# A change to a kernel

A Trainium2 kernel in raw Bass. Each change is traced through the code before it is run; then its result is given, and at the end why.

## The inputs

From the reference program:

~~~python
D_MODEL = 1024
BATCH = 1
SEQ = 512
DEPTH = 2
DEC_BATCH = 8
DEC_SEQ = 16
PAST_LEN = 512
CHUNK = 64
N_A_LAYERS = max(1, DEPTH // 2)
N_B_LAYERS = DEPTH - N_A_LAYERS
RMS_EPS = 1e-6
FFN_DIM = 2816
FFN_RES = 0.5
MLA_HEADS = 16
MLA_Q_LORA = 384
MLA_KV_LORA = 256
MLA_NOPE = 64
MLA_ROPE = 32
MLA_V = 64
ROPE_BASE = 10000.0
Q_BLOCK = 128
SWA_HEADS = 16
SWA_KV_HEADS = 4
SWA_HEAD_DIM = 64
SWA_REP = SWA_HEADS // SWA_KV_HEADS
WINDOW = 128
WINDOW_CHUNKS = WINDOW // CHUNK
N_BUCKETS = 32
MAX_DISTANCE = 128
NEG_INF = -1e30
kernel_name = "yoco_mla_swa_sink_macaron_step"
~~~

The reference program's inputs, by name, type and shape:

~~~text
x_prompt: float32 [1, 512, 1024]
x_sample: float32 [8, 16, 1024]
cache_mla_latent: float32 [1, 8, 512, 256]
cache_mla_krope: float32 [1, 8, 512, 32]
cache_swa_k: float32 [8, 128, 4, 64]
cache_swa_v: float32 [8, 128, 4, 64]
ffn_norm1: float32 [2, 1024]
ffn1_w_gate: float32 [2, 1024, 2816]
ffn1_w_up: float32 [2, 1024, 2816]
ffn1_w_down: float32 [2, 2816, 1024]
mix_norm: float32 [2, 1024]
ffn_norm2: float32 [2, 1024]
ffn2_w_gate: float32 [2, 1024, 2816]
ffn2_w_up: float32 [2, 1024, 2816]
ffn2_w_down: float32 [2, 2816, 1024]
mla_w_dq: float32 [1, 1024, 384]
mla_q_norm: float32 [1, 384]
mla_w_uq: float32 [1, 384, 1536]
mla_w_dkv: float32 [1, 1024, 288]
mla_kv_norm: float32 [1, 256]
mla_w_uk: float32 [1, 256, 16, 64]
mla_w_uv: float32 [1, 256, 16, 64]
mla_w_o: float32 [1, 1024, 1024]
kv_norm: float32 [1024]
w_kv_shared: float32 [1024, 512]
swa_w_q: float32 [1, 1024, 1024]
swa_sinks: float32 [1, 16]
swa_w_o: float32 [1, 1024, 1024]
rel_bias: float32 [32, 16]
final_norm: float32 [1024]
~~~

## The kernel

This version passes the check below. Parts that the changes do not touch are left out, as marked.

~~~python
import math
from contextlib import ExitStack
import numpy as np
import concourse.bass as bass
from concourse import mybir
F32 = mybir.dt.float32
F32R = mybir.dt.float32r
ALU = mybir.AluOpType
ACT = mybir.ActivationFunctionType
AX = mybir.AxisListType
P = 128
D = 1024
SEQ = 512
NB = 8
SQ = 16
T = SEQ + NB * SQ
PAST = 512
F = 2816
CHUNK = 64
EPS = 1e-6
NH = 16
QL, KL, NOPE, ROPE, VD = 384, 256, 64, 32, 64
KVH, REP, HD = 4, 4, 64
# ... lines 24 to 30 left out
QKD = NOPE + ROPE
# ... lines 32 to 61 left out
EPS_COL = SINKS_COL + KVH
CONST_COLS = 96
# ... lines 64 to 76 left out
for _name, _k in (("ffn0", FFN_OUT), ("wo", N_OUT), ("ffn1", FFN_OUT), ("ffn2", FFN_OUT),
                  ("swao", N_OUT), ("ffn3", FFN_OUT), ("end", 0)):
    OUT_BASE[_name] = _n
    _n += _k
PROJ_BASE, _n = {}, 0
for _name, _k in (("lat", 6), ("dq", 6), ("uk", 8), ("uv", 8), ("uq", 24), ("ukT", 16), ("uvs", 16),
                  ("kv", 8), ("swaq", 16), ("end", 0)):
    PROJ_BASE[_name] = _n
    _n += _k
PROJ_USED = {"lat": [6], "dq": [6], "uk": [8], "uv": [8], "uq": [12, 24], "ukT": [16], "uvs": [16],
             "kv": [6, 8], "swaq": [6, 12, 16]}
OUT_USED = [6, 12, 16]
BY_UNIT = [(d, h) for ds in ((0, 1, 2), (3, 4, 5), (6, 7)) for h in range(2) for d in ds]
STG = 3
# ... lines 91 to 96 left out
def lot(i, n):
    return slice(i * n, (i + 1) * n)
def program(nc, a, ctx):
    sb = lambda name, cols, dt=F32: ctx.enter_context(nc.sbuf_tensor(name, [P, cols], dt))
    sem = lambda name: ctx.enter_context(nc.semaphore(name))
# ... lines 102 to 106 left out
    consts = sb("consts", CONST_COLS)
# ... lines 108 to 110 left out
    xs = sb("xs", DT * T)
    kvt = sb("kvt", 4 * T)
    spare = sb("spare", 4208)
    split = sb("split", 2 * DT * T, F32R)
    acts = sb("acts", 2 * 4 * T, F32R)
    x = xs[:, :].rearrange("p (d t) -> p d t", t=T)
    kv = kvt[:, :].rearrange("p (m t) -> p m t", t=T)
    sp_hi, sp_lo = (split[:, lot(i, DT * T)].rearrange("p (d t) -> p d t", t=T) for i in range(2))
    act_hi, act_lo = (acts[:, lot(i, 4 * T)].rearrange("p (f t) -> p f t", t=T) for i in range(2))
    rstd, std, acc = (work[:, lot(i, T)] for i in range(3))
# ... lines 121 to 123 left out
    eps, eps_q = consts[:, EPS_COL:EPS_COL + 1], consts[:, EPS_COL + 1:EPS_COL + 2]
    latf = spare[:, 0:2 * T].rearrange("p (m t) -> p m t", t=T)
    krf = spare[0:ROPE, 2 * T:3 * T]
    rope_cos, rope_sin = spare[:, 3 * T:4 * T], spare[:, 4 * T:5 * T]
# ... lines 128 to 134 stand in the diff
    cq_hi, cq_lo = (split[:, lot(i, 3 * T)].rearrange("p (m t) -> p m t", t=T) for i in range(2))
    qlat = xs[:, 0:4096].rearrange("p (c b n) -> p c b n", c=2, b=NB)
    qrs = kvt[0:ROPE, 0:2048].rearrange("p (b n) -> p b n", b=NB)
    c_latT = work[:, 0:4 * LKEYS].rearrange("p (s c k) -> p s c k", s=2, c=2)
    c_krT = [work[0:ROPE, 4 * LKEYS:5 * LKEYS], spare[0:ROPE, 3488:3488 + LKEYS]]
    c_lat = work[:, 5 * LKEYS:5 * LKEYS + 2048].rearrange("p (s k c) -> p s k c", s=2, k=4)
    s_p = spare[:, 1920:1920 + 2 * LKEYS].rearrange("p (s k) -> p s k", s=2)
    s_few = [kvt[0:SQ, 2048:2560], spare[0:SQ, 2976:3488]]
    s_pt = xs[:, 4096:5120].rearrange("p (k n) -> p k n", k=4)
    s_stat = spare[:, 4016:4032].rearrange("p (s k) -> p s k", s=2)
    ol_hi = acts[:, 0:4096].rearrange("p (c h t) -> p c h t", c=2, h=NH)
    ol_lo = split[:, 0:DT * T].rearrange("p (d t) -> p d t", t=T)[:, :, 0:SEQ].rearrange("p d (j t) -> p d j t", t=P)
# ... lines 147 to 150 left out
    p_pt = kvt[:, 0:1536].rearrange("p (s t) -> p s t", s=3)
    p_stat = spare[:, 4032:4048].rearrange("p (s k) -> p s k", s=4)
    wq_p = xs[:, 0:4096].rearrange("p (g n r q) -> p g n r q", g=2, n=8, r=REP)
    wq_s = xs[:, 4096:5120].rearrange("p (g b r q) -> p g b r q", g=2, b=NB, r=REP)
# ... lines 155 to 162 left out
    w_vn = spare[0:SQ, 3696:4208]
    psa = ctx.enter_context(nc.psum_tensor("psa", [P, 4, 512], F32))
    psb = ctx.enter_context(nc.psum_tensor("psb", [P, 4, 512], F32))
    consts_in, bias_out, parked, x_back, tables_in, rope_in, ident_in = (sem(s) for s in (
        "consts_in", "bias_out", "parked", "x_back", "tables_in", "rope_in", "ident_in"))
    x_in = [sem(f"x_in{h}") for h in range(2)]
    landed = [sem(f"w_landed{i}") for i in range(RAW_SLOTS)]
# ... lines 170 to 175 stand in the diff
    out_mm, x_upd, stored, kr_stored = (sem(s) for s in ("out_mm", "x_upd", "stored", "kr_stored"))
    y_done = [sem(f"y_done{h}") for h in range(2)]
    proj_mm, proj_out = sem("proj_mm"), sem("proj_out")
    m_sq, m_sum, m_std, m_rstd = (sem(s) for s in ("m_sq", "m_sum", "m_std", "m_rstd"))
    lat_fin, lat_hid, lat_split, cq_hid, cq_split, qs_hid, qs_split, roped, uv_hid = (sem(s) for s in (
        "lat_fin", "lat_hid", "lat_split", "cq_hid", "cq_split", "qs_hid", "qs_split", "roped", "uv_hid"))
    stg_out = [sem(f"stg_out{i}") for i in range(STG)]
    qrs_in = sem("qrs_in")
    ck_in, cv_in = ([sem(f"{n}_in{i}") for i in range(2)] for n in ("ck", "cv"))
    s_new = sem("s_new")
    s_mm, s_stats, s_exp, s_nrm, s_tr, s_ptd, s_fewd, s_pv, s_olat = (sem(s) for s in (
        "s_mm", "s_stats", "s_exp", "s_nrm", "s_tr", "s_ptd", "s_fewd", "s_pv", "s_olat"))
    qk_in, v_in = [sem(f"qk_in{i}") for i in range(2)], [sem(f"v_in{i}") for i in range(2)]
    kr_in = sem("kr_in")
    a_mm, a_stats, a_exp, a_nrm, a_tr, a_ptd, a_pv, a_hid, a_out = (sem(s) for s in (
        "a_mm", "a_stats", "a_exp", "a_nrm", "a_tr", "a_ptd", "a_pv", "a_hid", "a_out"))
    v_tr, v_out, wb_in, wk_in, wk_new = (sem(s) for s in ("v_tr", "v_out", "wb_in", "wk_in", "wk_new"))
    wk_ins = [sem(f"wk_in{i}") for i in range(2)]
    b_hid, b_sink = sem("b_hid"), sem("b_sink")
    b_mm, b_s, b_stats, b_exp, b_nrm, b_tr, b_ptd, b_pv, b_out, b_vn = (sem(s) for s in (
# ... lines 196 to 204 left out
    def used(u, j):
# ... lines 206 to 211 left out
        if name in ("wo", "swao"):
            return out_mm, OUT_BASE[name] + OUT_USED[k]
        return proj_mm, PROJ_BASE[name] + PROJ_USED[name][k]
    def load_piece(sp, u, j, it=None):
        p = FIRST_PIECE[u] + j
        if p >= RAW_SLOTS:
            sp.wait_ge(w_lo, at(it, 12, p - RAW_SLOTS + 1))
        n = PIECES[u][j] * P
        src = a["w"][p, :, 0:n] if it is None else a["w"][bass.ds(it * 12 + p, 1), :, :].rearrange("o p n -> p (o n)")
        sp.dma_start(raw[:, (p % RAW_SLOTS) * PIECE:(p % RAW_SLOTS) * PIECE + n], src).then_inc(landed[p % RAW_SLOTS], 16)
    def load_unit(sp, u, it=None):
        for j in range(len(PIECES[u])):
            load_piece(sp, u, j, it)
    def split_hi(act, u, j, it=None):
        p = FIRST_PIECE[u] + j
        act.wait_ge(landed[p % RAW_SLOTS], at(it, 48, 16 * (p // RAW_SLOTS + 1)))
        back = 2 if j < 2 else 4
        users = [v for v in range(u - back, -1, -back) if j < len(PIECES[v])]
        if users:
            s, v = used(users[0], j)
            if it is not None:
                name = UNITS[u][0] if UNITS[u][0].startswith("ffn") else UNITS[u - 1][0]
                k = u - UNIT_OF[name][0]
                s, v = (gu_mm, GU * int(name[3]) + 2 * (k - 1)) if j < 2 else (
                    out_mm, OUT_BASE[name] + N_OUT * ((k - 4) // 2 + 1))
            act.wait_ge(s, at(it, 8 if j < 2 else 32, v))
        n = PIECES[u][j] * P
        nc.scalar.activation(slots(u, j)[0][:, 0:n], raw[:, (p % RAW_SLOTS) * PIECE:(p % RAW_SLOTS) * PIECE + n],
                             ACT.Copy).then_inc(w_hi, 1)
    def split_lo(pool, u, j, it=None):
        p = FIRST_PIECE[u] + j
        pool.wait_ge(w_hi, at(it, 12, p + 1))
        n = PIECES[u][j] * P
        hi, lo = slots(u, j)
        nc.gpsimd.tensor_tensor(lo[:, 0:n], raw[:, (p % RAW_SLOTS) * PIECE:(p % RAW_SLOTS) * PIECE + n],
                                hi[:, 0:n].bitcast(F32), ALU.subtract).then_inc(w_lo, 1)
    def split_hi_unit(act, u):
        for j in range(len(PIECES[u])):
            split_hi(act, u, j)
    def split_lo_unit(pool, u, it=None):
        for j in range(len(PIECES[u])):
            split_lo(pool, u, j, it)
# ... lines 254 to 257 left out
    def x_ready(eng, s, i):
# ... lines 259 to 268 left out
        elif s == 4:
            if i == 0:
                eng.wait_ge(proj_mm, PROJ_BASE["kv"] + 8)
        else:
            eng.wait_ge(x_upd, OUT_BASE[{1: "ffn0", 3: "ffn1", 5: "ffn2", 7: "ffn3"}[s]] + FFN_OUT - N_OUT + i + 1)
    def norm_hi(act, s, i):
        d, h = ORDER[i]
        x_ready(act, s, i)
        nc.scalar.activation(sp_hi[:, d, half(h)], x[:, d, half(h)], ACT.Copy,
                             scale=consts[:, DT * s + d:DT * s + d + 1]).then_inc(n_hi, 1)
# ... lines 279 to 299 left out
    def act_norm_ahead(act, s, u):
        for i in range(4):
            norm_hi(act, s, i)
        if s == 0:
            split_hi(act, 0, 0)
            split_hi(act, 0, 1)
# ... lines 306 to 308 left out
        if s == 0:
            split_hi(act, 0, 2)
        split_hi(act, u + 1, 0)
        norm_hi(act, s, 12)
        norm_hi(act, s, 13)
        split_hi(act, u + 1, 1)
# ... lines 315 to 317 left out
    def dve_norm(dve, s, i):
# ... lines 319 to 321 left out
        nc.vector.scalar_tensor_tensor(out=sp_lo[:, d, half(h)], in0=x[:, d, half(h)],
                                       scalar=consts[:, DT * s + d:DT * s + d + 1],
# ... lines 324 to 337 left out
            norm_add(pool, s, i)
    def sum_bank(s, h):
        return psa[:, h, 0:HT] if s == N_FINAL else psb[:, h, 0:HT]
# ... lines 341 to 346 stand in the diff
        nc.scalar.activation(std[:, half(h)], sum_bank(s, h), ACT.Sqrt, bias=eps, scale=1.0 / D).then_inc(n_std, 1)
    def dve_rstd(dve, s, h):
        r = SUM_OF[s]
        dve.wait_ge(n_std, 2 * r + h + 1)
        nc.vector.reciprocal(rstd[:, half(h)], std[:, half(h)]).then_inc(n_rstd, 1)
    def pe_gate_up(pe, i, it, off, h, bank_free=None):
# ... lines 353 to 507 left out
    def pe_bank(pe, name, g, entry):
# ... lines 509 to 512 left out
        elif n >= 4:
            pe.wait_ge(proj_out, n - 3)
        return n % 4
    def act_squares(act, src, m, name):
        for h in range(2):
            for k in range(m):
                act.wait_ge(proj_out, PROJ_BASE[name] + 2 * k + h + 1)
# ... lines 520 to 526 left out
    def act_m_std(act, n, bank, first, e=eps, over=1.0):
        act.wait_ge(*first)
        for h in range(2):
            act.wait_ge(m_sum, first_sum(bank) + h + 1)
            nc.scalar.activation(std[:, half(h)], psb[:, bank + h, 0:HT], ACT.Sqrt, bias=e, scale=over / n).then_inc(m_std, 1)
    def first_sum(bank):
        return 0 if bank == 2 else 2
    def dve_m_rstd(dve, dst, first):
        for h in range(2):
            dve.wait_ge(m_std, first + h + 1)
            nc.vector.reciprocal(dst[:, half(h)], std[:, half(h)]).then_inc(m_rstd, 1)
        dve.wait_ge(m_rstd, first + 2)
    U = lambda name, k=0: UNIT_OF[name][k]
    def pe_latent_proj(pe):
        for name in ("lat", "dq"):
            pe_weights(pe, U(name))
            for g in range(6):
# ... lines 544 to 551 left out
                if name == "lat" and m == 0:
                    pe.wait_ge(x_upd, OUT_BASE["wo"])
# ... lines 554 to 558 left out
        for g in range(8):
            bank = pe_bank(pe, "uk", g, None)
            for k in range(2):
                last = mm3(psa[:, bank, :], tiles(U("uk"), k * 8 + g), (lat_hi[:, k, :], lat_lo[:, k, :]), k == 0, k == 1)
# ... lines 563 to 566 left out
        pe_weights(pe, U("uv"))
        for g in range(8):
            kt, e = g // 2, g % 2
            bank = pe_bank(pe, "uv", g, None)
            for k in range(2):
                hi, lo = tiles(U("uv"), k * 8 + e * 4, 4)
                last = mm3(psa[:, bank, :], (lat_hi[:, k, lot(kt, P)], lat_lo[:, k, lot(kt, P)]), (hi, lo), k == 0, k == 1)
            last.then_inc(proj_mm, 1)
        for g in range(24):
            m, h = g // 2, g % 2
            if g % 12 == 0:
                pe_weights(pe, U("uq", g // 12))
            pe.wait_ge(cq_split, 3)
            bank = pe_bank(pe, "uq", g, None)
            for k in range(3):
                last = mm3(psa[:, bank, 0:HT], tiles(U("uq", m // 6), (m % 6) * 3 + k), (cq_hi[:, k, half(h)], cq_lo[:, k, half(h)]),
                           k == 0, k == 2)
            last.then_inc(proj_mm, 1)
        pe_weights(pe, U("ukT"))
        for g in range(NH):
            p, e = g // 2, g % 2
            rows = slice(NOPE * e, NOPE * (e + 1))
            bank = pe_bank(pe, "ukT", g, None)
            pe.wait_ge(qs_split, p + 1)
            for ct in range(2):
                hi, lo = tiles(U("ukT"), 2 * p + ct)
                last = mm3(psa[:, bank, lot(ct, P)], (hi[rows, :], lo[rows, :]), (qs_hi[rows, p, :], qs_lo[rows, p, :]), True, True)
            last.then_inc(proj_mm, 1)
    def act_latent_proj(act):
        act_std(act, N_MLA, 0)
        act_std(act, N_MLA, 1)
        split_hi_unit(act, U("dq"))
        act_squares(act, latf, 2, "lat")
        act_m_std(act, KL, 2, (n_rstd, 2 * (SUM_OF[N_MLA] + 1)))
        split_hi_unit(act, U("uk"))
        for m in range(2):
            act.wait_ge(lat_fin, 2 * m + 2)
            nc.scalar.activation(lat_hi[:, m, :], latf[:, m, 0:SEQ], ACT.Copy).then_inc(lat_hid, 1)
        split_hi_unit(act, U("uv"))
        act.wait_ge(m_sum, 2)
        act_squares(act, cq, 3, "dq")
        act_m_std(act, QL, 0, (m_rstd, 2), eps_q, S_SCALE ** -2)
        act.wait_ge(proj_mm, PROJ_BASE["uk"])
        for m in range(3):
            nc.scalar.activation(cq_hi[:, m, :], cq[:, m, :], ACT.Copy,
                                 scale=consts[:, GQ_COL + m:GQ_COL + m + 1]).then_inc(cq_hid, 1)
        for u in UNIT_OF["uq"]:
            split_hi_unit(act, u)
        for m in range(8):
            act.wait_ge(proj_out, PROJ_BASE["uq"] + 2 * m + 2)
# ... lines 617 to 625 stand in the diff
        if j >= STG:
            eng.wait_ge(stg_out[j % STG], 16 * (j // STG))
        return stg[j % STG]
    def dve_latent_proj(dve):
        for h in range(2):
            dve_rstd(dve, N_MLA, h)
        dve.wait_ge(n_rstd, 2 * (SUM_OF[N_MLA] + 1))
        def scaled(name, g, dst, scale, rows=P):
            n = PROJ_BASE[name] + g
            dve.wait_ge(proj_mm, n + 1)
            nc.vector.tensor_tensor(dst, psa[0:rows, n % 4, 0:HT], scale[0:rows, half(g % 2)], ALU.mult).then_inc(proj_out, 1)
        dve.wait_ge(bias_out, 16)
        for g in range(6):
            m, h = g // 2, g % 2
            scaled("lat", g, latf[:, m, half(h)] if m < 2 else krf[:, half(h)], rstd, P if m < 2 else ROPE)
        dve.wait_ge(rope_in, 32)
        dve.wait_ge(proj_out, PROJ_BASE["dq"])
# ... lines 643 to 648 stand in the diff
                nc.vector.scalar_tensor_tensor(out=latf[:, m, half(h)], in0=latf[:, m, half(h)],
                                               scalar=consts[:, GKV_COL + m:GKV_COL + m + 1], in1=r_kv[:, half(h)],
                                               op0=ALU.mult, op1=ALU.mult).then_inc(lat_fin, 1)
        for g in range(2, 6):
            scaled("dq", g, cq[:, g // 2, half(g % 2)], rstd)
        for m in range(2):
            dve.wait_ge(lat_hid, m + 1)
            nc.vector.tensor_tensor(lat_lo[:, m, :], latf[:, m, 0:SEQ], lat_hi[:, m, :].bitcast(F32), ALU.subtract).then_inc(lat_split, 1)
        dve.wait_ge(parked, 16)
        def staged_copy(name, g, j):
            n = PROJ_BASE[name] + g
            dve.wait_ge(proj_mm, n + 1)
            dst = stage_slot(dve, j)
            nc.vector.tensor_copy(dst[:, 0:SEQ], psa[:, n % 4, :]).then_inc(proj_out, 1)
        for g in range(8):
            staged_copy("uk", g, g)
        dve_m_rstd(dve, r_q, 2)
        for m in range(3):
            dve.wait_ge(cq_hid, m + 1)
            nc.vector.scalar_tensor_tensor(out=cq_lo[:, m, :], in0=cq[:, m, :], scalar=consts[:, GQ_COL + m:GQ_COL + m + 1],
                                           in1=cq_hi[:, m, :].bitcast(F32), op0=ALU.mult, op1=ALU.subtract).then_inc(cq_split, 1)
        for g in range(8):
            staged_copy("uv", g, 8 + g)
        for m in range(12):
            dst = stage_slot(dve, 16 + m)
            for h in range(2):
                scaled("uq", 2 * m + h, dst[:, half(h)], r_q)
            if m < 8:
                dve.wait_ge(qs_hid, m + 1)
                nc.vector.tensor_tensor(qs_lo[:, m, :], dst[:, SEQ:T], qs_hi[:, m, :].bitcast(F32), ALU.subtract).then_inc(qs_split, 1)
# ... lines 679 to 684 stand in the diff
            nc.vector.tensor_copy(qlat[:, :, :, lot(g, SQ)],
                                  psa[:, n % 4, 0:2 * P].rearrange("p (c b q) -> p c b q", c=2, b=NB)).then_inc(proj_out, 1)
    def dve_rope(dve, t, rows, k):
        base = 4 * k
# ... lines 689 to 694 stand in the diff
        nc.vector.tensor_tensor(tt, tt, rope_sin[0:rows, :], ALU.mult).then_inc(roped, 1)
        dve.wait_ge(roped, base + 3)
        nc.vector.tensor_tensor(t, t, tt, ALU.add).then_inc(roped, 1)
    def pe_sampled(pe):
        def scores(t):
            b, m, s = t // 2, t % 2, (t // 2) % 2
            if m == 0:
                pe.wait_ge(ck_in[s], 32 * (b // 2 + 1))
                pe.wait_ge(s_new, 2 * (b + 1))
            if t >= 2:
# ... lines 705 to 711 stand in the diff
            for c in range(2):
                keys, out = lot(c, LKEYS // 2), psa[:, 2 * (t % 2) + c, 0:LKEYS // 2]
                for ct in range(2):
                    nc.tensor.matmul(out, qlat[:, ct, b, rows], c_latT[:, s, ct, keys], start=ct == 0, stop=False)
                last = nc.tensor.matmul(out, qrs[:, b, rows], c_krT[s][:, keys], start=False, stop=True)
            last.then_inc(s_mm, 1)
        def turn(t):
# ... lines 719 to 722 left out
            few = psb[0:SQ, 2, :]
            if m:
                for ct in range(2):
                    nc.tensor.transpose(few[:, (2 + ct) * P:(3 + ct) * P], latf[:, ct, SEQ + b * SQ:SEQ + (b + 1) * SQ], ident[:, :])
            nc.tensor.transpose(few[:, lot(m, P)], s_p[:, t % 2, SEQ:SEQ + SQ], ident[:, :])
# ... lines 728 to 732 left out
        def values(b):
# ... lines 734 to 744 left out
            last.then_inc(s_pv, 1)
        scores(0)
        scores(1)
        for t in range(2 * NB):
            turn(t)
            if t + 2 < 2 * NB:
# ... lines 751 to 753 left out
        values(NB - 1)
        pe_weights(pe, U("uvs"))
        pe.wait_ge(s_olat, 4 * NB)
        for g in range(NH):
            bank = pe_bank(pe, "uvs", g, [(s_exp, 2 * NB)])
            for k in range(2):
                hi, lo = tiles(U("uvs"), k * 8 + g // 2)
                last = mm3(psa[:, bank, 0:P], (hi, lo), (ol_hi[:, k, g, :], ol_lo[:, (k * NH + g) // 4, g % 4, :]), k == 0, k == 1)
# ... lines 762 to 779 stand in the diff
            if t >= 2:
                act.wait_ge(s_tr, t - 1)
# ... lines 782 to 791 stand in the diff
            if m == 0 and b:
                act.wait_ge(s_pv, b)
            nc.scalar.activation(s_pt[:, :, lot(m, P)], psb[:, t % 2, :].rearrange("p (k n) -> p k n", k=4), ACT.Copy).then_inc(s_ptd, 1)
            if m:
                nc.scalar.activation(s_few[b % 2], psb[0:SQ, 2, :], ACT.Copy).then_inc(s_fewd, 1)
    def dve_sampled(dve):
        def stats(t):
            dve.wait_ge(s_mm, t + 1)
# ... lines 800 to 809 left out
        def latents(b):
            dve.wait_ge(s_pv, b + 1)
            for ct in range(2):
                src = psb[:, 3, lot(ct, 2 * P)].rearrange("p (d j q) -> p d j q", d=4, j=4)
                hi = ol_hi[:, ct, :, lot(b, SQ)].rearrange("p (d j) q -> p d j q", d=4)
                lo = ol_lo[:, 4 * ct:4 * ct + 4, :, lot(b, SQ)]
# ... lines 816 to 818 left out
        for t in range(2 * NB):
# ... lines 820 to 823 left out
        latents(NB - 2)
        latents(NB - 1)
        for g in range(NH):
            n = PROJ_BASE["uvs"] + g
            rows = lot(g % 2, VD)
            dve.wait_ge(proj_mm, n + 1)
            hi, lo = sp_hi[rows, g // 2, SEQ:T], sp_lo[rows, g // 2, SEQ:T]
            nc.vector.tensor_copy(hi, psa[rows, n % 4, 0:P]).then_inc(uv_hid, 1)
            dve.wait_ge(uv_hid, g + 1)
            nc.vector.tensor_tensor(lo, psa[rows, n % 4, 0:P], hi.bitcast(F32), ALU.subtract).then_inc(proj_out, 1)
    NTASK = 4 * NH
    def pe_prompt(pe):
        def scores(t):
# ... lines 837 to 843 left out
            else:
                pe.wait_ge(proj_out, PROJ_BASE["kv"])
# ... lines 846 to 866 left out
        pe.wait_ge(s_olat, 4 * NB)
# ... lines 868 to 876 left out
    def act_prompt(act):
# ... lines 878 to 885 left out
        def head_hi(h):
            rows = lot(h % 2, VD)
            act.wait_ge(a_pv, 4 * h + 4)
            nc.scalar.activation(sp_hi[rows, h // 2, 0:SEQ], psb[rows, 2 + h % 2, :], ACT.Copy).then_inc(a_hid, 1)
# ... lines 890 to 902 left out
        head_hi(NH - 1)
    def dve_prompt(dve):
# ... lines 905 to 919 left out
        def head_out(h):
            rows = lot(h % 2, VD)
            dve.wait_ge(a_hid, h + 1)
            nc.vector.tensor_tensor(sp_lo[rows, h // 2, 0:SEQ], psb[rows, 2 + h % 2, :], sp_hi[rows, h // 2, 0:SEQ].bitcast(F32),
# ... lines 924 to 936 left out
        head_out(NH - 1)
# ... lines 938 to 948 left out
                last = mm3(psb[:, q % 4, 0:HT], tiles(u, (d % 3) * DT + k), (sp_hi[:, k, half(h)], sp_lo[:, k, half(h)]),
                           k == 0, k == DT - 1)
            last.then_inc(out_mm, 1)
# ... lines 952 to 957 stand in the diff
        for q, (d, h) in enumerate(BY_UNIT):
            dve_out(dve, OUT_BASE[name], None, 0, q, d, h, 1.0)
            if q == 13:
# ... lines 961 to 984 left out
    def act_kv(act):
        act_std(act, N_KV, 0)
        act_std(act, N_KV, 1)
        split_hi_unit(act, U("kv", 1))
        split_hi_unit(act, U("ffn2"))
        act_norm(act, 4)
    def pool_kv(pool):
        pool_norm(pool, N_KV)
        split_lo_unit(pool, U("kv", 1))
        split_lo_unit(pool, U("ffn2"))
    def dve_kv(dve):
# ... lines 996 to 998 left out
        for g in range(8):
            n = PROJ_BASE["kv"] + g
            dve.wait_ge(proj_mm, n + 1)
            nc.vector.tensor_tensor(kv[:, g // 2, half(g % 2)], psa[:, n % 4, 0:HT], rstd[:, half(g % 2)], ALU.mult).then_inc(proj_out, 1)
        for i in range(N_OUT):
            dve_norm(dve, 4, i)
    def w_parts(n):
        if n < 2:
            return [(0, CHUNK * (n + 1), 0, 0)]
# ... lines 1008 to 1013 stand in the diff
        pe.wait_ge(x_upd, OUT_BASE["swao"])
        pe.wait_ge(proj_out, PROJ_BASE["swaq"])
        for j in range(4):
            for odd in range(2):
                first = P * j + CHUNK * odd
                n = min(P, SEQ - first)
# ... lines 1020 to 1022 left out
        for g in range(16):
            m, e = g // 2, g % 2
            if m in (0, 3, 6) and e == 0:
                pe_weights(pe, U("swaq", m // 3))
            bank = pe_bank(pe, "swaq", g, [(up_out, 3 * GU)])
            cols = slice(0, SEQ) if e == 0 else slice(SEQ, T)
            for k in range(DT):
                if m == 0:
                    pe.wait_ge(n_lo, 16 * N_SWA + DT + k + 1)
                last = mm3(psa[:, bank, 0:cols.stop - cols.start], tiles(U("swaq", m // 3), (m % 3) * DT + k),
# ... lines 1033 to 1069 left out
        pe.wait_ge(proj_out, PROJ_BASE["end"])
# ... lines 1071 to 1079 left out
        def s_scores(t):
            bp, g = t // KVH, t % KVH
            rows = lot(g % 2, HD)
            if g == 0:
                pe.wait_ge(wk_ins[bp % 2], 64 * (bp // 2 + 1))
                pe.wait_ge(wk_new, 2 * (bp + 1))
                for b2 in range(2):
                    for g2 in range(2):
                        if b2 == 0 and g2 == 0 and bp:
                            pe.wait_ge(b_vn, bp)
                        new = slice(SEQ + (2 * bp + b2) * SQ, SEQ + (2 * bp + b2 + 1) * SQ)
                        last = nc.tensor.transpose(psa[0:SQ, 3, (2 * b2 + g2) * P:(2 * b2 + g2 + 1) * P], kv[:, 2 + g2, new], ident[:, :])
# ... lines 1092 to 1098 left out
        def s_turn(t):
# ... lines 1100 to 1102 left out
            nc.tensor.transpose(psb[0:SQ, t % 2, P:2 * P], w_p[:, t % 3, 0, 1 + WIN:1 + SKEYS], ident[:, :])
            nc.tensor.transpose(psb[:, t % 2, 0:P], w_p[:, t % 3, 0, 1:1 + WIN], ident[:, :]).then_inc(b_tr, 1)
        def s_values(t):
# ... lines 1106 to 1111 left out
            for b2 in range(2):
                out = psb[lot(e, HD), bank, lot(b2, HD)]
                nc.tensor.matmul(out, w_vc[2 * (bp % 2) + b2][:, g * HD:(g + 1) * HD], w_pt[:, t % 2, 0, lot(b2, HD)], start=True, stop=False)
                last = nc.tensor.matmul(out, w_vn[:, b2 * 256 + g * HD:b2 * 256 + (g + 1) * HD], w_pt[0:SQ, t % 2, 0, P + b2 * HD:P + (b2 + 1) * HD],
# ... lines 1116 to 1128 left out
    def act_window(act):
# ... lines 1130 to 1133 left out
            n = P if j < 3 else CHUNK
            nc.scalar.activation(w_v[0:n, 1, j, :], act_v[0:n, 1, :], ACT.Copy).then_inc(v_out, 1)
        split_hi_unit(act, U("swaq", 1))
# ... lines 1137 to 1143 stand in the diff
            st = w_stat[:, t % 3, :]
            for rp in range(2):
                nc.scalar.activation(w_p[:, t % 3, rp, 0:1 + kn], w_p[:, t % 3, rp, 0:1 + kn], ACT.Exp, bias=st[:, 4 + rp:5 + rp],
                                     accum_out=st[:, 8 + rp:9 + rp]).then_inc(b_exp, 1)
        def heads_hi(t):
            n, g2, bank = t // KVH, (t % KVH) // 2, 2 + (t // 2) % 2
            act.wait_ge(b_pv, t + 1)
            nc.scalar.activation(sp_hi[:, g2 * REP:(g2 + 1) * REP, lot(n, CHUNK)], psb[:, bank, 0:2 * P].rearrange("p (r q) -> p r q", r=REP),
# ... lines 1152 to 1157 stand in the diff
            if t >= 2:
                act.wait_ge(b_pv, t - 1)
            parts = w_parts(t // KVH)
            for i, (_, kn, _, _) in enumerate(parts):
                ins = nc.scalar.activation(w_pt[0:kn, t % 2, i, :], psb[0:kn, t % 2, lot(i, 2 * P)], ACT.Copy)
            ins.then_inc(b_ptd, 1)
# ... lines 1164 to 1170 stand in the diff
            nc.scalar.activation(w_p[:, t % 3, 0, 0:1 + SKEYS], w_p[:, t % 3, 0, 0:1 + SKEYS], ACT.Exp, bias=st[:, 4:5],
                                 accum_out=st[:, 8:9]).then_inc(b_exp, 1)
        def s_heads_hi(t):
# ... lines 1174 to 1178 left out
        for t in range(NSW):
# ... lines 1180 to 1184 left out
            nc.scalar.activation(w_pt[0:SQ, t % 2, 0, P:2 * P], psb[0:SQ, t % 2, P:2 * P], ACT.Copy)
            nc.scalar.activation(w_pt[:, t % 2, 0, 0:P], psb[:, t % 2, 0:P], ACT.Copy).then_inc(b_ptd, 1)
            if t % KVH == 0:
# ... lines 1188 to 1190 left out
                nc.scalar.activation(w_vn, psa[0:SQ, 3, :], ACT.Copy).then_inc(b_vn, 1)
# ... lines 1192 to 1194 left out
    def pair(out, t):
        bp, g2 = t // KVH, (t % KVH) // 2
        cols = slice(SEQ + 2 * bp * SQ, SEQ + 2 * (bp + 1) * SQ)
        return out[:, g2 * REP:(g2 + 1) * REP, cols].rearrange("p r (b q) -> p r b q", b=2)
    def pool_window(pool):
        pool_norm(pool, N_SWA)
        split_lo_unit(pool, U("swaq", 1))
        def new_keys(bp):
            if bp >= 2:
                pool.wait_ge(b_mm, NW + KVH * (bp - 1))
            for b2 in range(2):
                b = 2 * bp + b2
                nc.gpsimd.tensor_copy(w_kc[:, 2 * (bp % 2) + b2, :, WIN:SKEYS], kv[:, 0:2, SEQ + b * SQ:SEQ + (b + 1) * SQ]).then_inc(wk_new, 1)
        for t in range(NW):
            if t >= 3:
# ... lines 1210 to 1224 stand in the diff
            if t in (4, 8):
                new_keys(t // KVH + 1)
    def dve_window(dve):
# ... lines 1228 to 1231 left out
        for g in range(16):
            n = PROJ_BASE["swaq"] + g
            m, e = g // 2, g % 2
            dve.wait_ge(proj_mm, n + 1)
            if e == 0:
                src = psa[:, n % 4, :].rearrange("p (n q) -> p n q", q=CHUNK)
                dst, sc = wq_p[:, m // REP, :, m % REP, :], rstd[:, 0:SEQ].rearrange("p (n q) -> p n q", q=CHUNK)
            else:
                src = psa[:, n % 4, 0:P].rearrange("p (b q) -> p b q", q=SQ)
                dst, sc = wq_s[:, m // REP, :, m % REP, :], rstd[:, SEQ:T].rearrange("p (b q) -> p b q", q=SQ)
            nc.vector.tensor_tensor(dst, src, sc, ALU.mult).then_inc(proj_out, 1)
        dve.wait_ge(wb_in, 48 * NH)
# ... lines 1244 to 1324 left out
    def sp_start(sp):
        sp.dma_start(consts[:, :], a["consts"]).then_inc(consts_in, 16)
        sp.dma_start(ones[:, :], a["ones"]).then_inc(consts_in, 16)
        for h in range(2):
            sp.dma_start(x[:, :, half(h)], a["x"][:, :, half(h)]).then_inc(x_in[h], 16)
            if h == 0:
                load_piece(sp, 0, 0)
                load_piece(sp, 0, 1)
        load_piece(sp, 0, 2)
        load_piece(sp, 1, 0)
        sp.dma_start(ident[:, :], a["ident"]).then_inc(ident_in, 16)
        sp.dma_start(spare[0:BUCKETS, 0:NH], a["rel_bias"]).then_inc(tables_in, 16)
        sp.dma_start(spare[0:BUCKETS, NH:NH + RELS], a["onehot"]).then_inc(tables_in, 16)
    L_ROW = slice(512, 512 + RELS)
    def pe_bias(pe):
        pe.wait_ge(tables_in, 32)
        for q in range(BIAS_GROUPS):
            n = RELS // BIAS_GROUPS
            nc.tensor.matmul(psb[0:NH, q, 0:n], spare[0:BUCKETS, 0:NH], spare[0:BUCKETS, NH + q * n:NH + (q + 1) * n],
                             start=True, stop=True).then_inc(out_mm, 1)
    def dve_bias(dve):
        n = RELS // BIAS_GROUPS
        for q in range(BIAS_GROUPS):
            dve.wait_ge(out_mm, q + 1)
            nc.vector.tensor_copy(spare[0:NH, L_ROW.start + q * n:L_ROW.start + (q + 1) * n], psb[0:NH, q, 0:n]).then_inc(x_upd, 1)
    def sp_latent(sp):
        load_unit(sp, U("lat"))
        load_unit(sp, U("dq"))
# ... lines 1353 to 1357 left out
        load_unit(sp, U("uk"))
        sp.wait_ge(roped, 4)
        sp.dma_start(a["krope_out"], krf).then_inc(kr_stored, 16)
        sp.wait_ge(lat_fin, 4)
        sp.dma_start(a["lat_out"], latf).then_inc(stored, 16)
        load_unit(sp, U("uv"))
        load_unit(sp, U("uq", 0))
        def store(j, dst, src, s, v):
            sp.wait_ge(s, v)
            sp.dma_start(dst, src).then_inc(stg_out[j % STG], 16)
        for g in range(8):
            store(g, a["k_park"][lot(g, P), :], stg[g % STG][:, 0:SEQ], proj_out, PROJ_BASE["uk"] + g + 1)
        load_unit(sp, U("uq", 1))
        for g in range(8):
            j = 8 + g
            store(j, a["v_park"][lot(g // 2, P), lot(g % 2, 512)], stg[j % STG][:, 0:SEQ], proj_out, PROJ_BASE["uv"] + g + 1)
        for m in range(12):
            j = 16 + m
            if m < 8:
                store(j, a["q_park"][lot(m, P), :], stg[j % STG], proj_out, PROJ_BASE["uq"] + 2 * m + 2)
            else:
# ... lines 1379 to 1399 stand in the diff
        sp.wait_ge(kr_stored, 16)
        for s in range(2):
            sp.dma_start(p_k[NOPE:QKD, s, :], a["krope_out"][:, 0:SEQ]).then_inc(kr_in, 16)
        for h in range(NH):
# ... lines 1404 to 1406 left out
            sp.dma_start(p_q[0:NOPE, s, :], a["q_park"][lot(h, NOPE), 0:SEQ]).then_inc(qk_in[s], 16)
            sp.dma_start(p_q[NOPE:QKD, s, :], a["qr_park"][lot(h, ROPE), 0:SEQ]).then_inc(qk_in[s], 16)
# ... lines 1409 to 1413 left out
            if h == 2:
                load_unit(sp, U("wo", 1))
        load_unit(sp, U("wo", 2))
    def load_keys(sp, b):
        sp.dma_start(c_latT[:, b % 2, :, 0:PAST], a["c_latT"][b]).then_inc(ck_in[b % 2], 16)
        sp.dma_start(c_krT[b % 2][:, 0:PAST], a["c_krT"][b]).then_inc(ck_in[b % 2], 16)
    def load_values(sp, b):
        sp.dma_start(c_lat[:, b % 2, :, :], a["c_lat"][b]).then_inc(cv_in[b % 2], 16)
    def sp_window(sp):
        load_unit(sp, U("swaq", 0))
        load_unit(sp, U("swaq", 1))
# ... lines 1425 to 1427 left out
        load_unit(sp, U("swaq", 2))
        sp.wait_ge(n_std, 2 * (SUM_OF[N_SWA] + 1))
        sp.wait_ge(bias_out, 16)
        for h in range(NH):
# ... lines 1432 to 1434 left out
            for b2 in range(2):
                sp.dma_start(w_sbias[b2 * HD + r * SQ:b2 * HD + (r + 1) * SQ, g, :], rows[0:SQ, 0:SKEYS]).then_inc(wb_in, 16)
        sp.wait_ge(proj_out, PROJ_BASE["end"])
        for bp in range(NB // 2):
# ... lines 1439 to 1444 left out
            if bp == 1:
                load_unit(sp, U("swao", 0))
                load_unit(sp, U("swao", 1))
# ... lines 1448 to 1450 left out
        load_unit(sp, U("swao", 2))
    block = ctx.enter_context(nc.Block())
    @block.sync
    def _(sp):
        sp_start(sp)
        for j in range(1, 3):
            load_piece(sp, 1, j)
        sp_loop(sp, 0)
        sp.wait_ge(x_upd, BIAS_GROUPS)
        sp.dma_start(a["l_park"].rearrange("(h q w) -> h q w", q=CHUNK, w=RELS),
                     spare[0:NH, L_ROW].rearrange("h (o w) -> h o w", o=1).to_broadcast([NH, CHUNK, RELS])).then_inc(bias_out, 16)
        sp_latent(sp)
        sp_ffn(sp, 1)
        load_unit(sp, U("kv", 0))
        load_unit(sp, U("kv", 1))
        load_unit(sp, U("ffn2"))
        sp.wait_ge(proj_out, PROJ_BASE["swaq"])
        sp.dma_start(a["kv_out"], kv).then_inc(stored, 16)
        load_unit(sp, U("ffn2", 1))
# ... lines 1470 to 1480 left out
    def _(pe):
# ... lines 1482 to 1485 left out
        pe_out_proj(pe, "wo", [(a_ptd, NTASK), (a_out, NH)])
        pe_ffn(pe, 1, [(a_exp, NTASK)])
        pe_kv(pe)
        pe_ffn(pe, 2, [(proj_out, PROJ_BASE["swaq"])])
        pe_window(pe)
        pe_out_proj(pe, "swao", [(b_ptd, NW + NSW), (b_out, (NW + NSW) // 2)])
        pe_ffn(pe, 3, [(b_s, NW + 2 * NSW), (b_vn, NB // 2)])
        pe_norm_sum(pe, N_FINAL, 1)
    @block.scalar
    def _(act):
# ... lines 1496 to 1501 left out
        act_out_proj(act, "wo", 2, [U("wo", 2), U("ffn1")])
        act_ffn(act, 1)
        act_norm(act, N_KV)
        act_kv(act)
        act_ffn(act, 2)
        act_norm(act, N_SWA)
# ... lines 1508 to 1516 stand in the diff
                                 scale=consts[:, DT * N_FINAL + d:DT * N_FINAL + d + 1]).then_inc(n_gain, 1)
        act_std(act, N_FINAL, 1)
    @block.gpsimd
    def _(pool):
        pool_norm(pool, 0, 1)
        pool.wait_ge(w_lo, 2)
        split_lo(pool, 0, 2)
        pool_ffn(pool, 0)
# ... lines 1525 to 1531 stand in the diff
        pool_ffn(pool, 1)
        pool_kv(pool)
        pool_ffn(pool, 2)
        pool_window(pool)
        split_lo_unit(pool, U("swao", 2))
        split_lo_unit(pool, U("ffn3"))
# ... lines 1538 to 1545 left out
    def _(dve):
# ... lines 1547 to 1560 left out
        dve_out_proj(dve, "wo", 2, 16)
# ... lines 1562 to 1565 left out
        dve_out_proj(dve, "swao", 6, 32)
# ... lines 1567 to 1573 left out
def rope_tables():
    inv = np.float32(10000.0) ** (-np.arange(0, ROPE, 2, dtype=np.float32) / np.float32(ROPE))
    pos = np.concatenate([np.arange(SEQ)] + [PAST + np.arange(SQ)] * NB).astype(np.float32)
# ... lines 1577 to 1579 left out
    return [np.ascontiguousarray(np.tile(t, (P // ROPE, 1)), np.float32) for t in block]
# ... lines 1581 to 1591 left out
def pack_weights(i):
# ... lines 1593 to 1611 left out
    uk, uv = i["mla_w_uk"][0].reshape(KL, -1), i["mla_w_uv"][0].reshape(KL, -1)
# ... lines 1613 to 1615 left out
    uq = i["mla_w_uq"][0].reshape(QL, NH, QKD)
# ... lines 1617 to 1624 left out
    wo = i["swa_w_o"][0].reshape(2, 2, REP, HD, D).transpose(0, 2, 1, 3, 4).reshape(-1, D)
# ... lines 1626 to 1631 left out
def device_inputs(i):
# ... lines 1633 to 1639 left out
    consts = np.zeros((P, CONST_COLS), np.float32)
# ... lines 1641 to 1679 left out
~~~

## The check

Each version is built for the chip and then run in the instruction-level simulator with its race detector on. The run must end, and the outputs must be finite and agree with the reference within bounds. A version can fail by a data race, a semaphore race, a deadlock, NaN or inf, wrong values, a read of memory that it has not written, or a refusal by the build. The simulator fills memory that was never written with NaN and refuses most reads of bytes that still belong to an earlier tile.

## Change 1, to the kernel above

~~~diff
--- before.py
+++ after.py
@@ -128,7 +128,7 @@
     r_kv = spare[:, 5 * T:6 * T]
     r_q = acc
     cq = kvt[:, 0:3 * T].rearrange("p (m t) -> p m t", t=T)
-    turned = kvt[:, 3 * T:4 * T]
+    turned = r_kv
     stg = [work[:, 3840:4480], work[:, 4480:5120], xs[:, 4096:4736]]
     lat_hi, lat_lo = (acts[:, lot(i, 2 * SEQ)].rearrange("p (m t) -> p m t", t=SEQ) for i in range(2))
     qs_hi, qs_lo = (acts[:, 2048 + i * 1024:3072 + i * 1024].rearrange("p (m t) -> p m t", t=P) for i in range(2))
@@ -170,6 +170,7 @@
     w_hi, w_lo = sem("w_hi"), sem("w_lo")
     n_hi, n_lo, n_sq, n_own, n_sum, n_std, n_rstd, n_gain = (sem(s) for s in (
         "n_hi", "n_lo", "n_sq", "n_own", "n_sum", "n_std", "n_rstd", "n_gain"))
+    warmed = sem("warmed")
     n_acc = [sem(f"n_acc{h}") for h in range(2)]
     gu_mm, gate_out, up_out, silu_done, prod_done, act_hid, act_split = (sem(s) for s in (
         "gu_mm", "gate_out", "up_out", "silu_done", "prod_done", "act_hid", "act_split"))
@@ -341,6 +342,10 @@
     def pe_norm_sum(pe, s, h):
         pe.wait_ge(n_acc[h], ADDS * (SUM_OF[s] + 1))
         nc.tensor.matmul(sum_bank(s, h), ones[:, :], acc[:, half(h)], start=True, stop=True).then_inc(n_sum, 1)
+    def act_table(act, n):
+        if n:
+            act.wait_ge(warmed, n)
+        nc.scalar.activation(consts[:, CONST_COLS - 1:CONST_COLS], eps, ACT.Sqrt).then_inc(warmed, 1)
     def act_std(act, s, h):
         r = SUM_OF[s]
         act.wait_ge(n_sum, 2 * r + h + 1)
@@ -617,9 +622,8 @@
             if m == 5:
                 split_hi_unit(act, U("ukT"))
             nc.scalar.activation(qs_hi[:, m, :], stg[(16 + m) % STG][:, SEQ:T], ACT.Copy).then_inc(qs_hid, 1)
-        split_hi_unit(act, U("uvs"))
     def pool_latent_proj(pool):
-        for name in ("dq", "uk", "uv", "uq", "ukT", "uvs"):
+        for name in ("dq", "uk", "uv", "uq", "ukT"):
             for u in UNIT_OF[name]:
                 split_lo_unit(pool, u)
     def stage_slot(eng, j):
@@ -643,6 +647,7 @@
         dve_rope(dve, krf, ROPE, 0)
         for g in range(2):
             scaled("dq", g, cq[:, g // 2, half(g % 2)], rstd)
+        dve.wait_ge(roped, 4)
         dve_m_rstd(dve, r_kv, 0)
         for m in range(2):
             for h in range(2):
@@ -679,6 +684,10 @@
             else:
                 dve.wait_ge(proj_out, PROJ_BASE["uq"] + 2 * m + 2)
                 dve_rope(dve, dst, P, m - 7)
+                dve.wait_ge(roped, 4 * (m - 7) + 4)
+                for e in range(P // ROPE):
+                    nc.vector.tensor_copy(qrs[:, :, lot((m - 8) * (P // ROPE) + e, SQ)],
+                                          dst[lot(e, ROPE), SEQ:T].rearrange("r (b q) -> r b q", q=SQ)).then_inc(qrs_in, 1)
         for g in range(NH):
             n = PROJ_BASE["ukT"] + g
             dve.wait_ge(proj_mm, n + 1)
@@ -689,6 +698,7 @@
         tt = turned[0:rows, :]
         if k:
             dve.wait_ge(roped, base)
+            dve.wait_ge(lat_fin, 4)
         nc.vector.stream_shuffle(tt, t, [(i + ROPE // 2) % ROPE for i in range(ROPE)]).then_inc(roped, 1)
         dve.wait_ge(roped, base + 1)
         nc.vector.tensor_tensor(t, t, rope_cos[0:rows, :], ALU.mult).then_inc(roped, 1)
@@ -705,7 +715,7 @@
                 pe.wait_ge(s_exp, t - 1)
             else:
                 pe.wait_ge(proj_out, PROJ_BASE["uvs"])
-                pe.wait_ge(qrs_in, 16 * NH)
+                pe.wait_ge(qrs_in, NH)
                 pe.wait_ge(ident_in, 16)
                 pe.wait_ge(roped, 4)
             rows = lot(m, P)
@@ -762,18 +772,19 @@
             last.then_inc(proj_mm, 1)
     def s_scores(t):
         return psa[:, 2 * (t % 2):2 * (t % 2) + 2, 0:LKEYS // 2]
+    SPLIT_TURNS = {1: (U("uvs"), 0), 3: (U("uvs"), 1), 5: (U("wo"), 0), 7: (U("wo"), 1), 9: (U("wo"), 2)}
     def pool_sampled(pool):
         for b in range(NB):
             fresh = slice(SEQ + b * SQ, SEQ + (b + 1) * SQ)
             if b >= 2:
                 pool.wait_ge(s_mm, 2 * (b - 1))
             elif b == 0:
-                pool.wait_ge(proj_out, PROJ_BASE["uvs"])
+                pool.wait_ge(proj_out, PROJ_BASE["ukT"])
                 pool.wait_ge(roped, 20)
-                for j in range(STG):
-                    pool.wait_ge(stg_out[j], 16 * ((28 - j + STG - 1) // STG))
             nc.gpsimd.tensor_copy(c_latT[:, b % 2, :, PAST:LKEYS], latf[:, :, fresh]).then_inc(s_new, 1)
             nc.gpsimd.tensor_copy(c_krT[b % 2][:, PAST:LKEYS], krf[:, fresh]).then_inc(s_new, 1)
+            if 2 * b - 3 in SPLIT_TURNS:
+                split_lo(pool, *SPLIT_TURNS[2 * b - 3])
     def act_sampled(act):
         def exps(t):
             act.wait_ge(s_stats, t + 1)
@@ -782,10 +793,11 @@
             st = s_stat[:, t % 2, :]
             nc.scalar.activation(s_p[:, t % 2, :].rearrange("p (c k) -> p c k", c=2), s_scores(t), ACT.Exp,
                                  bias=st[:, 1:2], accum_out=st[:, 2:3]).then_inc(s_exp, 1)
-        split_hi_unit(act, U("wo"))
         exps(0)
         for t in range(2 * NB):
             b, m = t // 2, t % 2
+            if t in SPLIT_TURNS:
+                split_hi(act, *SPLIT_TURNS[t])
             if t + 1 < 2 * NB:
                 exps(t + 1)
             act.wait_ge(s_tr, t + 1)
@@ -952,6 +964,7 @@
     def act_out_proj(act, name, after, follow):
         for u in follow:
             split_hi_unit(act, u)
+        act_table(act, 0 if name == "wo" else 1)
         act_norm_ahead(act, after, follow[-1])
     def dve_out_proj(dve, name, after, back):
         dve.wait_ge(x_back, back)
@@ -1008,6 +1021,7 @@
         return [(0, WIN, n % 2, (n - 2) // 2), (WIN, CHUNK, n % 2, n // 2)]
     NW = (SEQ // CHUNK) * KVH
     NSW = (NB // 2) * KVH
+    WO_TURNS = {6 + 2 * j: (U("swao", 0), j) for j in range(3)} | {18 + 2 * j: (U("swao", 1), j) for j in range(3)}
     def w_keys(n):
         return CHUNK * (min(n, 2) + 1)
     def pe_window(pe):
@@ -1137,7 +1151,6 @@
         act_std(act, N_SWA, 0)
         act_std(act, N_SWA, 1)
         split_hi_unit(act, U("swaq", 2))
-        split_hi_unit(act, U("swao", 0))
         def exps(t):
             kn = w_keys(t // KVH)
             act.wait_ge(b_stats, t + 1)
@@ -1152,6 +1165,8 @@
                                  ACT.Copy).then_inc(b_hid, 1)
         exps(0)
         for t in range(NW):
+            if t in WO_TURNS:
+                split_hi(act, *WO_TURNS[t])
             if t + 1 < NW:
                 exps(t + 1)
             act.wait_ge(b_tr, t + 1)
@@ -1164,7 +1179,6 @@
             if t % 2 == 1 and t >= 3:
                 heads_hi(t - 2)
         heads_hi(NW - 1)
-        split_hi_unit(act, U("swao", 1))
         def s_exps(t):
             act.wait_ge(b_stats, NW + t + 1)
             st = w_stat[:, t % 3, :]
@@ -1210,15 +1224,16 @@
                 pool.wait_ge(b_exp, 2 * (t - 2))
             elif t == 0:
                 pool.wait_ge(n_std, 2 * (SUM_OF[N_SWA] + 1))
-            else:
-                split_lo_unit(pool, (U("swaq", 2), U("swao", 0))[t - 1])
-            if t == 8:
+            if t == 3:
                 pool.wait_ge(proj_out, PROJ_BASE["end"])
                 new_keys(0)
                 new_keys(1)
             g = t % KVH
             nc.gpsimd.tensor_copy(w_p[:, t % 3, :, 0:1], consts[:, SINK_COL + 2 * g:SINK_COL + 2 * g + 2].rearrange("p (r o) -> p r o", o=1)).then_inc(b_sink, 1)
-        split_lo_unit(pool, U("swao", 1))
+            if t == 0:
+                split_lo_unit(pool, U("swaq", 2))
+            if t - 2 in WO_TURNS:
+                split_lo(pool, *WO_TURNS[t - 2])
         for t in range(NSW):
             pool.wait_ge(b_exp, 2 * NW + max(t - 2, 0))
             nc.gpsimd.tensor_copy(w_p[:, t % 3, 0, 0:1], consts[:, SINKS_COL + t % KVH:SINKS_COL + t % KVH + 1]).then_inc(b_sink, 1)
@@ -1379,21 +1394,26 @@
                 store(j, a["qr_park"][lot(m - 8, P), :], stg[j % STG], roped, 4 * (m - 7) + 4)
             if m == 4:
                 load_unit(sp, U("ukT"))
+        sp.wait_ge(proj_out, PROJ_BASE["ukT"])
+        load_keys(sp, 0)
+        load_keys(sp, 1)
         for i in range(STG):
             sp.wait_ge(stg_out[i], 16 * ((28 - i + STG - 1) // STG))
-        sp.wait_ge(proj_out, PROJ_BASE["ukT"] + 1)
-        for h in range(NH):
-            sp.dma_start(qrs[:, :, lot(h, SQ)], a["qr_park"][lot(h, ROPE), SEQ:T].rearrange("r (b q) -> r b q", q=SQ)).then_inc(qrs_in, 16)
-        for b in range(2):
-            load_keys(sp, b)
-            load_values(sp, b)
+        sp.wait_ge(qrs_in, NH)
+        load_values(sp, 0)
+        load_values(sp, 1)
         load_unit(sp, U("uvs"))
-        load_unit(sp, U("wo"))
-        for b in range(2, NB):
-            sp.wait_ge(s_mm, 2 * (b - 1))
-            load_keys(sp, b)
-            sp.wait_ge(s_pv, b - 1)
-            load_values(sp, b)
+        load_piece(sp, U("wo"), 0)
+        load_piece(sp, U("wo"), 1)
+        for b in range(2, NB + 1):
+            if b < NB:
+                sp.wait_ge(s_mm, 2 * (b - 1))
+                load_keys(sp, b)
+            if b == 4:
+                load_piece(sp, U("wo"), 2)
+            if b > 2:
+                sp.wait_ge(s_pv, b - 2)
+                load_values(sp, b - 1)
         sp.wait_ge(s_pv, NB)
         sp.wait_ge(parked, 16)
         sp.dma_start(xs[:, :], a["park"]).then_inc(x_back, 16)
@@ -1508,9 +1528,10 @@
         act_window(act)
         act_out_proj(act, "swao", 6, [U("swao", 2), U("ffn3")])
         act_ffn(act, 3)
+        act_table(act, 2)
         for i, (d, h) in enumerate(ORDER):
             norm_square(act, N_FINAL, i)
-            if i == 12:
+            if i == 9:
                 act_std(act, N_FINAL, 0)
             act.wait_ge(n_sq, SQ_BASE[N_FINAL] + i + 1)
             nc.scalar.activation(x[:, d, half(h)], x[:, d, half(h)], ACT.Copy,
@@ -1525,7 +1546,7 @@
         pool_norm(pool, N_MLA)
         pool_latent_proj(pool)
         pool_sampled(pool)
-        for k in range(3):
+        for k in (1, 2):
             split_lo_unit(pool, U("wo", k))
         split_lo_unit(pool, U("ffn1"))
         pool_norm(pool, 2, 1)
~~~

### Trace

1. Hunks in order.
- `turned` moves from kvt[1920:2560] to `r_kv`, spare[3200:3840].
- New semaphore `warmed`; new `act_table` writes consts column 95.
- The uvs splits leave both latent projections.
- DVE waits `roped` 4 before writing `r_kv`.
- DVE now builds `qrs` from the stage slots, with 16 single increments of `qrs_in`.
- `dve_rope` waits `lat_fin` 4 when k > 0.
- PE waits `qrs_in` NH.
- `SPLIT_TURNS` is added; the pool's `stg_out` waits go, and its first wait becomes `PROJ_BASE["ukT"]`.
- ACT splits uvs and wo 0 at turns 1, 3, 5, 7, 9.
- `act_table` enters `act_out_proj`.
- `WO_TURNS` spreads swao 0 and 1 over ACT turns and pool turns; `new_keys(0)` and `new_keys(1)` move to t == 3.
- SP loads keys before the `stg_out` waits, values after them, and the value stream lags by one.
- The final norm calls `act_table(act, 2)` and `act_std` at i == 9; the pool's wo loop starts at 1.

2. `turned = r_kv`. Does rope 0 collide with the KV reciprocal? `dve_rope(dve, krf, ROPE, 0)` makes four increments, and `dve.wait_ge(roped, 4)` precedes `dve_m_rstd(dve, r_kv, 0)`. Rope k = 1..4 overwrites r_kv only after `dve.wait_ge(lat_fin, 4)`, when all four readers are done. Closed.

3. Does `c_krT[1]`, spare[0:32, 3488:4016], collide with rope 4 in spare[3200:3840]? `proj_out >= PROJ_BASE["ukT"]` alone is met before rope 4. But SP has first executed the store of m = 11, which waits `roped` 4*4+4 = 20. The pool also waits `roped` 20. Closed.

4. `qrs` is kvt[0:32, 0:2048] and cq is kvt[:, 0:1920]. ACT's last cq reads give `cq_hid`, and DVE waits on those before making `cq_lo`. The uq matmuls wait `cq_split` 3 and DVE waits their `proj_mm`, so cq is dead by m = 8. m = 8..11 with e = 0..3 gives heads 0..15 and 16 increments, which equals NH. The copy has one SBUF input, starting at partition 0, 32, 64 or 96, and output at partition 0. It reads dst after `roped` 4*(m-7)+4: 8 for m = 8, 20 for m = 11. PE reads after `qrs_in` NH. Closed.

5. Key loads. `c_latT` is work[0:2112] and covers rstd, std and r_q (1280:1920). The last r_q read is the scaled uq of m = 11, counted in `proj_out >= PROJ_BASE["ukT"]`. `c_krT[0]` is work[2112:2640], clear of the stage slots. Closed for these.

6. Value loads. `c_lat` is work[2640:4688] and overlaps stage slots 0 (3840:4480) and 1 (4480:5120). SP waits `stg_out` 160, 144, 144 and then `qrs_in` 16 before `load_values`. The counts match: slot 0 holds j = 0..27, ten stores; slots 1 and 2 nine each. Closed.

7. Stage slot 2 is xs[4096:4736], and `s_pt` is xs[4096:5120]. Who orders the store of j = 26 (m = 10, 26 % 3 = 2) before ACT writes s_pt? Turn 0 of ACT writes `s_pt[:, :, lot(0, P)]`: columns 4096:4224, 4352:4480, 4608:4736 and 4864:4992. Three of those runs lie in slot 2. No j = 29 exists, so no `stage_slot` call waits for store 26.

8. The chain to that write: ACT waits `s_tr` 1, from PE turn 0, after `scores(0)`. The printed waits of scores(0) are `ck_in[0]` 32, `s_new` 2, `proj_out` at uvs, `qrs_in` NH, `ident_in` 16 and `roped` 4.
- `qrs_in` now comes from DVE, which only reads the slot itself.
- `s_new` comes from the pool, whose `stg_out` waits were removed.
- `ck_in` comes from `load_keys(sp, 0)`, now issued before `sp.wait_ge(stg_out[i], ...)`.

Before the change both SP and the pool had passed those waits first.

9. Could other edges help? ACT's first uvs `split_hi` is at t = 1, after the t = 0 s_pt write. `values(0)` waits on values loaded after `stg_out`, but it reads s_pt and so comes after the write. Lines 719 to 722 of `turn` are left out and could carry another wait.

10. Does queue order supply the edge? The store and the key load both leave SP. The Trainium skill (DMA: Bandwidth & Descriptors) says completion is not FIFO per issuing engine, though on one SDMA engine a later completion implies that earlier reads finished. With 128 and 32 partitions k is 16 for all of these DMAs, so silicon probably finishes the slot read in time. The detector wants an ordering between accesses, and the only semaphore of this store is `stg_out[2]`, which no printed line on this path waits for. This is a probable unordered read against a write.

11. Sampled splits. ACT's order is uvs 0, uvs 1, wo 0, 1, 2 at t = 1..9. The pool at b = 2..6 gives 2b-3 = 1..9, the same order, and afterwards wo units 1 and 2. SP issues wo piece 2 at b = 4 after `s_mm` 6. With four raw slots (48 = 16*3 for 12 pieces) its wait is the uvs 0 `w_lo`, from pool b = 2. No cycle.

12. Lagged values. At b = 3 SP waits `s_pv` 1 and loads values 2 into slot 0; at b = 8 it waits `s_pv` 6 and loads values 7 into slot 1, whose last user was 5. Keys 4 follow `s_pv` 1, well before scores(8), issued at t = 6. Closed.

13. `act_table`. Calls use n = 0, 1, 2 and each waits for the previous increment, so column 95 is written in order. The input is eps, finite. `consts` has 96 columns and EPS_COL+1 is the last named one; EPS_COL's value is left out. No printed reader touches column 95.

14. Window splits. swao 0 goes at ACT 6, 8, 10 and pool 8, 10, 12; swao 1 at ACT 18, 20, 22 and pool 20, 22, 24. The order agrees. ACT at t = 6 needs sinks up to 7, and the pool blocks only after writing sink 8. At pool t == 3 the `PROJ_BASE["end"]` wait needs swaq 2, split at t == 0. No cycle. The sink of slot 2 now comes earlier; the layout of w_p is left out.

15. `act_std` at i == 9 needs every half-0 square by then. ORDER is left out. The passing value 12 excludes an order whose last half-0 entry is 13; a half-major order ends half 0 at 7 and closes this.

16. Ranking. The one fault the printed lines support is store 26 reading xs[4096:4736] against ACT's first `s_pt` write, after both guards on `stg_out` left that path. It depends on whether the detector credits SP queue order through `ck_in`. Deadlock and wrong values look unlikely. The forecast is a data race, with a pass as the alternative.

Verdict before the run: it fails with a data race (chance of passing: 36 in 100).

### Result

The version passed the check.

## Why change 1 passed

A near version failed with a data race:

~~~text
RaceCondition: Serialization hazard (Pool instruction with Q7 core 2 reading SBUF partitions 32-47 then Pool instruction with Q7 core 0 reading SBUF partitions 32-47): the earlier instruction is Pool instruction #108 and engine Pool is only synchronized with Pool instructions through #106 when the current instruction issues; two Q7 cores both reading, or both writing, the same 16 SBUF partitions at the same time can corrupt data and hang the Pool engine (seen on trn2 hardware). Make the Pool engine wait for the earlier instruction's completion before it issues the current one.
Earlier instruction:
[cut]
~~~

From that version to this one:

~~~diff
--- before.py
+++ after.py
@@ -627,8 +627,4 @@
             for u in UNIT_OF[name]:
                 split_lo_unit(pool, u)
-        for h in range(NH):
-            tile, e = divmod(h, P // ROPE)
-            pool.wait_ge(roped, 4 * (tile + 1) + 4)
-            nc.gpsimd.tensor_copy(qrs[:, :, lot(h, SQ)], stg[(24 + tile) % STG][lot(e, ROPE), SEQ:T].rearrange("r (b q) -> r b q", q=SQ)).then_inc(qrs_in, 1)
     def stage_slot(eng, j):
         if j >= STG:
@@ -680,6 +676,4 @@
             staged_copy("uv", g, 8 + g)
         for m in range(12):
-            if m == 11:
-                dve.wait_ge(qrs_in, P // ROPE)
             dst = stage_slot(dve, 16 + m)
             for h in range(2):
@@ -691,4 +685,8 @@
                 dve.wait_ge(proj_out, PROJ_BASE["uq"] + 2 * m + 2)
                 dve_rope(dve, dst, P, m - 7)
+                dve.wait_ge(roped, 4 * (m - 7) + 4)
+                for e in range(P // ROPE):
+                    nc.vector.tensor_copy(qrs[:, :, lot((m - 8) * (P // ROPE) + e, SQ)],
+                                          dst[lot(e, ROPE), SEQ:T].rearrange("r (b q) -> r b q", q=SQ)).then_inc(qrs_in, 1)
         for g in range(NH):
             n = PROJ_BASE["ukT"] + g
~~~

The head copies that fill `qrs` are the tightest place. Each reads `dst[lot(e, ROPE), SEQ:T]`, starting at partition 0, 32, 64 or 96. Here `nc.vector.tensor_copy` issues them after `dve.wait_ge(roped, 4 * (m - 7) + 4)`, and PE waits `qrs_in` NH = 16, matching 4 tiles times 4 heads.

The near version issued the same copies with `nc.gpsimd.tensor_copy`, after the Pool splits. The deciding rule comes from the message: two Q7 cores must not both read the same 16 partitions at once, and cores count from the operand's start partition. With start 32, core 0 reads partitions 32-47; in a 128-partition instruction core 2 reads them. The later instruction is likely the e = 1 copy and #108 likely the last `split_lo`; the message names no pair. Pool was synchronized only through #106, and `pool.wait_ge(roped, ...)` waits on DVE, whose increment did not cover #108. On Vector there are no Q7 cores, so the hazard goes. Slot reuse also becomes same-engine: m = 11 takes m = 8's slot 0, and by then DVE has waited on its own `proj_out` and `roped` increments of m = 9 and 10, issued after the m = 8 copies, so `dve.wait_ge(qrs_in, P // ROPE)` is no longer needed.

On a chip. No chip run of this version is shown, and a pass in the simulator leaves that open.

The trace in hindsight. Step 10 went wrong. It recounted the skill page correctly, that a later completion on one SDMA engine's queue implies earlier reads have finished, then set it aside with "The detector wants an ordering between accesses", which nothing supports. Store 26 only reads `xs[4096:4736]`, so finished reading is all the `s_pt` write needs. Both DMAs leave SP; the 128-partition key load likely spreads over all 16 engines, and PE waits `ck_in[0]` 32 before `scores(0)`. That closes steps 7 to 9 by the page's rule; that the detector credits this edge is only inferred from the pass, since the near version's message concerns another place and lines 719 to 722, left out, may carry another wait. The passing version raised no race there. Step 16 took the same error over when it ranked this as the supported fault and forecast a data race.

Step 4 checked partition starts and counts for the Vector copies but not why Vector rather than Pool matters. Step 15's remark that the old value 12 excludes some orders does not test i == 9; it closes only for the half-major order it supposes.

To carry over. When small copies with shifted start partitions are added, check which engine issues them: on Pool, compare each operand's Q7 core map with that of earlier unfinished Pool instructions. When a guard on a DMA's source buffer is dropped, check whether a later awaited DMA on the same queue and engines already implies that the read has finished.
